# A change to a kernel

A Trainium2 kernel in Tile for eight cores. Each change is traced through the code before it is run; then its result is given, and at the end why.

## The inputs

From the reference program:

~~~python
D_MODEL = 1024
BATCH = 1
SEQ = 2048
DEPTH = 1
D_MIX = D_MODEL
D_LRU = D_MIX // 2
LRU_HEADS = 8
LRU_HEAD_DIM = D_LRU // LRU_HEADS
CONV_WIDTH = 4
LRU_C = 8.0
D_GLA = D_MIX - D_LRU
GLA_HEADS = 4
GLA_DV = D_GLA // GLA_HEADS
GLA_DK = GLA_DV // 2
GLA_GATE_RANK = 16
GLA_GATE_NORM = 16.0
GLA_CHUNK = 64
N_GROUPS = 4
EXPERTS_PER_GROUP = 8
N_EXPERTS = N_GROUPS * EXPERTS_PER_GROUP
TOP_K = 2
D_EXPERT = D_MODEL // 2
MOE_BLOCK = 256
D_IN_PROJ = 2 * D_LRU + 2 * GLA_HEADS * GLA_DK + 2 * D_GLA + GLA_GATE_RANK
EPS = 1e-6
kernel_name = "hybrid_rglru_gla_hmoe_adaln"
_drawn_inputs = setup_float32
def setup_float32(seed: int = 0) -> dict:
    key = jax.random.key(0)
    ks = jax.random.split(key, 32)
    f32 = jnp.float32
    L = DEPTH
    qk = GLA_HEADS * GLA_DK
    def nrm(k, shape, scale):
        return jax.random.normal(k, shape, f32) * scale
    a_c = jax.random.uniform(ks[14], (L, D_LRU), f32, 0.9, 0.999)
    a_base = a_c ** (1.0 / LRU_C)
    lru_lambda = jnp.log(a_base) - jnp.log1p(-a_base)
    return {
        "x": nrm(ks[0], (BATCH, SEQ, D_MODEL), 1.0),
        "c": nrm(ks[1], (BATCH, D_MODEL), 1.0),
        "w_ada": nrm(ks[2], (L, D_MODEL, 6 * D_MODEL), D_MODEL ** -0.5),
        "b_ada": nrm(ks[3], (L, 6 * D_MODEL), 0.02),
        "g_mix": 1.0 + nrm(ks[4], (L, D_MODEL), 0.1),
        "g_ffn": 1.0 + nrm(ks[5], (L, D_MODEL), 0.1),
        "g_final": 1.0 + nrm(ks[6], (D_MODEL,), 0.1),
        "w_in": nrm(ks[7], (L, D_MODEL, D_IN_PROJ), D_MODEL ** -0.5),
        "conv_w": nrm(ks[8], (L, CONV_WIDTH, D_LRU), CONV_WIDTH ** -0.5),
        "conv_b": nrm(ks[9], (L, D_LRU), 0.02),
        "lru_wr": nrm(ks[10], (L, LRU_HEADS, LRU_HEAD_DIM, LRU_HEAD_DIM), LRU_HEAD_DIM ** -0.5),
        "lru_br": nrm(ks[11], (L, D_LRU), 0.02),
        "lru_wi": nrm(ks[12], (L, LRU_HEADS, LRU_HEAD_DIM, LRU_HEAD_DIM), LRU_HEAD_DIM ** -0.5),
        "lru_bi": nrm(ks[13], (L, D_LRU), 0.02),
        "lru_lambda": lru_lambda,
        "gla_wa2": nrm(ks[15], (L, GLA_GATE_RANK, qk), GLA_GATE_RANK ** -0.5),
        "gla_ba": nrm(ks[16], (L, qk), 0.02),
        "gla_gnorm": 1.0 + nrm(ks[17], (L, GLA_DV), 0.1),
        "w_out": nrm(ks[18], (L, D_MIX, D_MODEL), D_MIX ** -0.5),
        "w_coarse": nrm(ks[19], (L, D_MODEL, N_GROUPS), D_MODEL ** -0.5),
        "b_coarse": nrm(ks[20], (L, N_GROUPS), 0.01),
        "w_fine": nrm(ks[21], (L, D_MODEL, N_EXPERTS), D_MODEL ** -0.5),
        "b_fine": nrm(ks[22], (L, N_EXPERTS), 0.01),
        "w_gate": nrm(ks[23], (L, N_EXPERTS, D_MODEL, D_EXPERT), D_MODEL ** -0.5),
        "w_up": nrm(ks[24], (L, N_EXPERTS, D_MODEL, D_EXPERT), D_MODEL ** -0.5),
        "w_down": nrm(ks[25], (L, N_EXPERTS, D_EXPERT, D_MODEL), D_EXPERT ** -0.5),
    }
def setup_float32(seed=0):
    import zlib
    import numpy as np
    out = dict(_drawn_inputs(seed))
    spreads = {}
    factors = {'lru_br': 7.129, 'lru_bi': 4.157, 'gla_ba': 7.774, 'b_coarse': 24.418, 'b_fine': 18.445}
    for name, (base, spread) in spreads.items():
        noise = np.random.default_rng([zlib.crc32(name.encode()), seed]).standard_normal(out[name].shape)
        drawn = base * np.exp(spread * noise) if base else spread * noise
        out[name] = __import__('jax').numpy.asarray(drawn.astype(out[name].dtype))
    for name, factor in factors.items():
        out[name] = (out[name] * factor).astype(out[name].dtype)
    return out
def setup_inputs():
    return {k: jnp.asarray(v).astype(jnp.bfloat16) for k, v in setup_float32(0).items()}
~~~

## The kernel

This version passes the check below. Parts that the changes do not touch are left out, as marked.

~~~python
import numpy as np
import ml_dtypes
from concourse import mybir
import concourse.bass as bass
import concourse.tile as tile
from concourse.replica_groups import get_cc_xor_peer_info
F32 = mybir.dt.float32
BF = mybir.dt.bfloat16
U32 = mybir.dt.uint32
I32 = mybir.dt.int32
ALL = ("core_a", "core_b", "hbm")
G = [list(range(8))]
OP = mybir.AluOpType
ACT = mybir.ActivationFunctionType
AX = mybir.AxisListType
EPS = 1e-6
# ... lines 17 to 22 left out
def kernel(tc, ins, outs):
    nc = tc.nc
    V, A, T, GP, SP = nc.vector, nc.scalar, nc.tensor, nc.gpsimd, nc.sync
# ... lines 26 to 43 left out
    with ExitStack() as es:
        P = es.enter_context(tc.sbuf_pool(name="P", bufs=1))
        D = es.enter_context(tc.tile_pool(name="D", bufs=1, space=bass.MemoryType.DRAM))
# ... lines 47 to 50 left out
        P1 = e1.enter_context(tc.sbuf_pool(name="P1", bufs=1))
# ... lines 52 to 57 left out
        gt1bc, sh2bc, g2bc = bcs3
# ... lines 59 to 73 left out
        ident, trib, gmask = cb[:, 0:128], cb[:, 128:256], cb[:, 256:384]
# ... lines 75 to 84 left out
        A.dma_start(out=cb[:], in_=cst_d[:, :])
        SP.dma_start(out=wada[:, 0:2048], in_=ins["w_ada"][0, :, 0:2048])
        SP.dma_start(out=xt[:, 0], in_=x[bass.ds(pid * 256, 128), :])
        A.dma_start(out=xh[:], in_=x[bass.ds(((pid + 7) % 8) * 256 + 252, 4), :])
# ... lines 89 to 91 left out
        A.dma_start(out=tab[:], in_=table_d[bass.ds(pid, 1), :].broadcast_to([128, 16]))
# ... lines 93 to 95 left out
        for n, k in names[8:]:
            GP.dma_start(out=vrow[off[n]:off[n] + k, :], in_=ins[n].flatten().rearrange("(a p) -> a p", p=128))
# ... lines 98 to 101 left out
        V.memset(segm[:].rearrange("p (n c) -> p n c", c=64)[:, :, 0:1], 0.0)
        sg6 = P.tile([128, 6, 8], F32, name="sg6")
        V.memset(sg6[:], 1.0)
        V.memset(sg6[:, :, 0:1], 0.0)
        iota = P.tile([128, 256], BF, name="iota")
# ... lines 107 to 113 stand in the diff
        x1lo = P.tile([128, 2, 1024], BF, name="x1lo")
        gt2bc = P.tile([128, 1024], F32, name="gt2bc")
        gfin = P.tile([128, 1024], BF, name="gfin")
        mod = P.tile([128, 48], F32, name="mod")
# ... lines 118 to 120 left out
        zt = P1.tile([128, 1024], BF, name="zt")
        V.memset(zt[:], 0.0)
# ... lines 123 to 128 left out
        def spd(dep=None, **kw):
            d_ = SP.dma_start(**kw)
            if sp_last:
                tc.add_manual_dep(d_.ins, sp_last[-1].ins.name, mybir.DependencyInfo(mybir.DependencyClass.NoSync, mybir.DependencyReason.DATA), reason="order")
            if dep is not None:
                after(d_, dep, "pace")
            sp_last.append(d_)
            return d_
        def nosync(later, earlier):
            tc.add_manual_dep(later.ins, earlier.ins.name, mybir.DependencyInfo(mybir.DependencyClass.NoSync, mybir.DependencyReason.DATA), reason="order")
            return later
# ... lines 140 to 149 left out
        with ExitStack() as ep:
            ps = ep.enter_context(tc.psum_pool(name="ps1", bufs=1))
            A.preload_act_table_set(LNEXP)
            cth = P0.tile([128, 1], F32, name="cth")
            A.activation(cth[:], ccol[:], ACT.Exp, scale=-1.0)
            V.tensor_scalar(cth[:], cth[:], 1.0, None, op0=OP.add)
            V.reciprocal(cth[:], cth[:])
            cs = P1.tile([128, 2], BF, name="cs")
            V.tensor_tensor(cs[:, 0:1], cth[:], ccol[:], op=OP.mult)
            V.scalar_tensor_tensor(cs[:, 1:2], cth[:], ccol[:], cs[:, 0:1], op0=OP.mult, op1=OP.subtract)
# ... lines 160 to 166 stand in the diff
            def mod_part(j0, j1, mall, w_, ps, tag, si):
                n = j1 - j0
                pm = ps.tile([128, n, 2], F32, name="pm", tag=tag)
                for j in range(n):
                    T.matmul(pm[:, j, :], lhsT=w_[:, j * 128:(j + 1) * 128], rhs=cs[:], start=True, stop=True)
                V.tensor_reduce(mpart[:, j0:j1], pm[:], axis=AX.X, op=OP.add)
                cc0.remote_dma_broadcast_einops(mall[:], mpart[:, j0:j1], remote_sem=cc0.sems[si], repeat="R p f -> S p R f")
                return cc0.last_trigger
            def mod_sum(j0, j1, mall):
                V.tensor_reduce(mod[:, j0:j1], mall[:].rearrange("p r f -> p f r"), axis=AX.X, op=OP.add)
                return V.tensor_tensor(mod[:, j0:j1], mod[:, j0:j1], vec[:, j0:j1], op=OP.add)
            ss = P0.tile([128, 3], F32, name="ss")
# ... lines 179 to 217 left out
            s4 = P1.tile([128, 4], F32, name="s4")
# ... lines 219 to 241 left out
            for a_, b_ in [(256, 512), (1280, 1536), (1536, 2048)]:
                spd(dep=trig1 if first else None, out=win[:, :, a_:b_], in_=w_in[:, :, a_:b_])
                first = False
                if a_ == 256:
                    for bd, nm in ((bdr, "lru_wr"), (bdi, "lru_wi")):
                        src = ins[nm][0].rearrange("(t h) i j -> h i t j", h=2)
                        spd(out=bd[0:64, :, 0:64], in_=src[0])
                        spd(out=bd[64:128, :, 64:128], in_=src[1])
            wada2 = bcall[:, 0:4].rearrange("p k f -> p (k f)")
            spd(out=wada2, in_=ins["w_ada"][0, :, 2048:6144])
            for a_, b_ in [(1024, 1280), (512, 1024), (2048, 2560)]:
                spd(out=win[:, :, a_:b_], in_=w_in[:, :, a_:b_])
            for q in range(2):
                spd(out=w_out[:, 4 * q:4 * q + 4], in_=ins["w_out"][0].rearrange("(k p) f -> p k f", p=128)[:, 4 * q:4 * q + 4])
            spd(out=wr36[:, :, 0:4], in_=ins["w_coarse"][0].rearrange("(k p) f -> p k f", p=128))
            spd(out=wr36[:, :, 4:36], in_=ins["w_fine"][0].rearrange("(k p) f -> p k f", p=128))
            spd(out=b36[:, 0:4], in_=ins["b_coarse"])
            spd(out=b36[:, 4:36], in_=ins["b_fine"])
# ... lines 260 to 266 stand in the diff
            ps = ep.enter_context(tc.psum_pool(name="ps2", bufs=6))
            pacc = ep.enter_context(tc.psum_pool(name="pacc", bufs=1))
            last_mm = [None]
            def proj(c0, n, h0=4):
                p = ps.tile([128, 260], F32, name="pp", tag="t")
                for k in range(8):
                    last_mm[0] = T.matmul(p[0:n, 0:260 - h0], lhsT=win[:, k, c0:c0 + n], rhs=hT[:, k, h0:260], start=(k == 0), stop=(k == 7))
                return p
            tsum = M.tile([128, 4], F32, name="tsum")
# ... lines 276 to 321 left out
            V.tensor_copy(bl[:], bc4[:, :, :, 63:64].squeeze(3))
            bdif = M.tile([128, 2, 4, 64], F32, name="bdif")
            for j in range(2):
                V.tensor_tensor(bdif[:, j], bl[:, j].unsqueeze(2).to_broadcast([128, 4, 64]), bc4[:, j], op=OP.subtract)
            ekl = M.tile([128, 2, 256], F32, name="ekl")
            A.activation(ekl[:], bdif[:].rearrange("p j n c -> p j (n c)"), ACT.Exp, scale=1.0 / 16)
            dn = M.tile([128, 2, 4], F32, name="dn")
            A.activation(dn[:], bl[:], ACT.Exp, scale=1.0 / 16)
            eb = M.tile([128, 2, 256], F32, name="eb")
            enb = M.tile([128, 2, 256], F32, name="enb")
            A.activation(enb[:], bcum[:], ACT.Exp, scale=-1.0 / 16)
            bcs = M.tile([128, 2, 5], F32, name="bcs")
# ... lines 334 to 341 stand in the diff
            lx_proj(2)
            lx_conv(1)
            lx_gate(0)
            lx_proj(3)
# ... lines 346 to 349 left out
            trig2 = mod_part(16, 48, mall2, wada2, ps, "t", 1)
# ... lines 351 to 374 left out
            for a in range(2):
# ... lines 376 to 378 left out
                dst = kkm[:, a].rearrange("p (j q) (b c) -> p j (q b) c", q=2, c=64)[:, :, 0:4:3, :]
                V.tensor_copy(dst, pk[:])
            for q in range(2):
# ... lines 382 to 384 left out
                V.tensor_tensor(e2[:, qq], e2[:, qq], th[:, qq], op=OP.subtract)
                A.activation(e2[:, qq], e2[:, qq], ACT.Exp, scale=0.5)
            for j, p in enumerate((pk0, pk1)):
                V.tensor_tensor(kd[:, j], p[:, 0:256], enb[:, j], op=OP.mult)
            st = M.tile([128, 4, 2, 128], F32, name="st")
            Lb = M.tile([128, 2, 4, 128], BF, name="Lb")
            pkv = [pacc.tile([128, 4, 128], F32, name=f"pkv{j}") for j in range(2)]
            for n in range(4):
                a, hf = n // 2, (n % 2) * 64
                for j in range(2):
                    for q in range(2):
                        h = 2 * j + q
# ... lines 397 to 403 stand in the diff
                        V.scalar_tensor_tensor(dst, st[:, n - 1, j], dn[:, j, n:n + 1], pkv[n % 2][:, (n // 2) * 2 + j], op0=OP.mult, op1=OP.add)
            for q in range(2):
                qq = slice(2 * q, 2 * q + 2)
                V.scalar_tensor_tensor(u[:, qq], u[:, qq], 0.5, e2[:, qq], op0=OP.mult, op1=OP.mult)
# ... lines 408 to 418 stand in the diff
            for n in range(1, 4):
                A.copy(Lb[:, :, n], st[:, n - 1])
            A.activation(eb[:], bcum[:], ACT.Exp, scale=1.0 / 16)
            qd = M.tile([128, 4, 256], BF, name="qd")
            qdd = M.tile([128, 4, 256], BF, name="qdd")
            GP.memset(qd[:], 0.0)
            GP.memset(qdd[:], 0.0)
# ... lines 426 to 440 left out
            def dv(i_):
                if dvl:
                    nosync(i_, dvl[-1])
                dvl.append(i_)
                return i_
            tpre = nosync(A.preload_act_table_set("exp_and_others"), gy_last)
            for h in range(4):
                p = proj(2048 + h * 128, 128)
                gt_last = nosync(A.activation(gt_[:, h], p[:, 0:256], ACT.Tanh, scale=0.5), tpre)
                dv(V.scalar_tensor_tensor(gs[:, h], gt_[:, h], 1.0, p[:, 0:256], op0=OP.add, op1=OP.mult))
            sh = [128, 6, 8]
            mk = tab[:, 0:8].unsqueeze(1).to_broadcast(sh)
# ... lines 453 to 459 stand in the diff
            scm = M.tile([128, 2, 4, 128], BF, name="scm")
            pscs = []
            for a in range(2):
                psc = ps.tile([128, 4, 128], F32, name="psc", tag="t")
                for h in range(4):
                    T.matmul(psc[:, h], lhsT=kd[:, h // 2, a * 128:(a + 1) * 128], rhs=qd[:, h, a * 128:(a + 1) * 128], start=True, stop=True)
                pscs.append(psc)
            def mask_sc(a):
                dv(V.tensor_tensor(scm[:, a], pscs[a][:], gmask.unsqueeze(1).to_broadcast([128, 4, 128]), op=OP.mult))
            mask_sc(0)
            dv(V.tensor_tensor(wts[:], wts[:], mk, op=OP.mult))
            hin = M.tile([128, 4], F32, name="hin")
# ... lines 472 to 481 stand in the diff
            mhl = M.tile([128, 2, 32], BF, name="mhl")
            V.tensor_copy(mhl[:, 0], mod[:, 16:48])
# ... lines 484 to 494 stand in the diff
            def wtiles(pool, i):
                return tuple(pool.tile([128, 8, 512], BF, name=f"sw{m}{i}") for m in "gu") + (pool.tile([128, 4, 1024], BF, name=f"swd{i}"),)
            def load_w(dst, src, dep=None):
                if len(wloads) > 1:
# ... lines 499 to 501 left out
                d_ = spd(dep=dep, out=dst, in_=src)
                if dep2 is not None:
                    after(d_, dep2, "window")
                wloads.append(d_)
            wloads = []
            def load_static(i, which, dep=None):
                for q in which:
                    dst, src = sww[i][q], (wg_all, wu_all, wd_all)[q]
                    load_w(dst[:], src[:, bass.ds(pid * 4 + i, 1)].squeeze(1), dep)
            sww = [wtiles(WT, 0), [WT.tile([128, 8, 512], BF, name=f"sw{m}1") for m in "gu"]]
            load_static(0, (0, 1, 2))
            load_static(1, (0, 1))
            GP.tensor_scalar(gs[:], gs[:], col("gla_gnorm"), 0.5, op0=OP.mult, op1=OP.mult)
            def mod_rows(i, dst):
                for hf in range(2):
# ... lines 517 to 526 stand in the diff
                j = h // 2
                dst = dsts[h]
                for a in range(2):
                    T.matmul(dst[:, a * 128:(a + 1) * 128], lhsT=vt[:, a, h * 128:(h + 1) * 128], rhs=scm[:, a, h], start=True, stop=False)
# ... lines 531 to 537 stand in the diff
                dv(V.tensor_tensor_scan(hl[:, t], aa[:, t], u[:, t], hin[:, t:t + 1], op0=OP.mult, op1=OP.add))
                GP.tensor_tensor(mixin[:, t], hl[:, t], gy[:, t], op=OP.mult)
            def norm_head(h):
# ... lines 541 to 563 stand in the diff
        rt = PB.tile([128, 2, 4], F32, name="rt")
# ... lines 565 to 574 stand in the diff
            h2hi = C.tile([128, 2, 1024], BF, name="h2hi")
            h2lo = C.tile([128, 2, 1024], BF, name="h2lo")
            h2T = [C.tile([128, 8, 128], BF, name=f"h2T{i}") for i in range(2)]
            jk = C.tile([128, 1024], BF, name="jk")
            ss2 = C.tile([128, 2, 2], F32, name="ss2")
            rs2 = C.tile([128, 2], F32, name="rs2")
            lg = C.tile([128, 2, 36], F32, name="lg")
            pw = [[pw_.tile([128, 512], F32, name=f"pw{a}{hf}") for hf in range(2)] for a in range(2)]
            def wout(a, hf, k0, k1):
                for k in range(k0, k1):
                    T.matmul(pw[a][hf][:], lhsT=mixin[:, k, a * 128:(a + 1) * 128], rhs=w_out[:, k, hf * 512:(hf + 1) * 512], start=(k == 0), stop=(k == 7))
            def x1_mul(a, hf):
                sl = slice(hf * 512, (hf + 1) * 512)
                dv(V.tensor_tensor(x1[:, a, sl], pw[a][hf][:], gt1bc[:, sl], op=OP.mult))
            def x1_add(a, hf, E=V):
                sl = slice(hf * 512, (hf + 1) * 512)
                i_ = E.tensor_tensor(x1[:, a, sl], x1[:, a, sl], xt[:, a, sl], op=OP.add)
# ... lines 592 to 601 stand in the diff
                    dv(V.scalar_tensor_tensor(h2f[:, a, sl], x1[:, a, sl], rs2[:, a:a + 1], g2bc[:, sl], op0=OP.mult, op1=OP.mult))
                    dv(V.tensor_tensor(h2f[:, a, sl], h2f[:, a, sl], sh2bc[:, sl], op=OP.add))
                    A.copy(h2hi[:, a, sl], h2f[:, a, sl])
            def send(cc, a):
                cc.remote_dma_broadcast_einops(h_d[a * 1024:(a + 1) * 1024, :].rearrange("(r p) d -> p r d", r=8), h2hi[:, a],
                                               remote_sem=cc.sems[a], repeat="R p d -> S p R d")
            def route(a):
                n = 2 if a else 1
                pts = [ps.tile([128, 8, 128], BF, name=f"pt2{q}", tag="t") for q in range(2)]
                for hf in range(n):
                    w_ = 8 // n
                    sl = slice(hf * w_ * 128, (hf + 1) * w_ * 128)
                    ks = slice(hf * w_, (hf + 1) * w_)
                    if a:
                        dv(V.tensor_tensor(h2lo[:, a, sl], h2f[:, a, sl], h2hi[:, a, sl], op=OP.subtract))
                    else:
                        GP.tensor_tensor(h2lo[:, a, sl], h2f[:, a, sl], h2hi[:, a, sl], op=OP.subtract)
                    for q, src in enumerate((h2hi, h2lo)):
                        for k in range(hf * w_, (hf + 1) * w_):
                            T.transpose(pts[q][:, k], src[:, a, k * 128:(k + 1) * 128], ident)
# ... lines 622 to 628 stand in the diff
                    for k in range(8):
                        T.matmul(pl[:], lhsT=h2T[q][:, k], rhs=wr36[:, k], start=False, stop=(k == 7 and q == 1))
                V.tensor_copy(lg[:, a], pl[:])
            cc = e2s.enter_context(tc.collective(replica_groups=G, shared_outs=[h_d[:], rall[:]], sems=3))
            for a in range(2):
                for k0 in (0, 4):
                    for hf in range(2):
                        wout(a, hf, k0, k0 + 4)
# ... lines 637 to 646 stand in the diff
            stat(1)
            norm2(1)
            send(cc, 1)
            route(0)
            route(1)
            cm = C.tile([128, 2, 1], F32, name="cm")
            V.tensor_reduce(cm[:].squeeze(2), lg[:, :, 0:4], axis=AX.X, op=OP.max)
            ce = C.tile([128, 2, 4], F32, name="ce")
            V.tensor_tensor(ce[:], lg[:, :, 0:4], cm[:].to_broadcast([128, 2, 4]), op=OP.subtract)
            oh = C.tile([128, 2, 4], F32, name="oh")
            for a in range(2):
                V.tensor_scalar(oh[:, a], lg[:, a, 0:4], cm[:, a], -1e30, op0=OP.is_lt, op1=OP.mult)
# ... lines 659 to 664 left out
            for a in range(2):
                V.tensor_tensor(fm[:, a].rearrange("p (g e) -> p g e", g=4), lg[:, a, 4:36].rearrange("p (g e) -> p g e", g=4),
                                oh[:, a].unsqueeze(2).to_broadcast([128, 4, 8]), op=OP.add)
# ... lines 668 to 670 left out
            dv = C.tile([128, 2], F32, name="dv")
            V.tensor_tensor(dv[:].unsqueeze(2), mx[:, :, 1:2], mx[:, :, 0:1], op=OP.subtract)
            dv_exp = A.activation(dv[:], dv[:], ACT.Exp)
            den = C.tile([128, 2], F32, name="den")
            V.scalar_tensor_tensor(den[:], dv[:], 1.0, cs_[:], op0=OP.add, op1=OP.mult)
            V.reciprocal(rt[:, :, 2:3].squeeze(2), den[:])
            rt_last = V.tensor_tensor(rt[:, :, 3:4], rt[:, :, 2:3], dv[:].unsqueeze(2), op=OP.mult)
            cc.remote_dma_broadcast_einops(rall[:], rt[:].rearrange("p a f -> p (a f)"), remote_sem=cc.sems[2], repeat="R p f -> S p R f")
# ... lines 679 to 687 stand in the diff
            wk = e3s.enter_context(tc.sbuf_pool(name="wk", bufs=2))
# ... lines 689 to 695 stand in the diff
            thr = Q.tile([128, 16], F32, name="thr")
            vals = Q.tile([128, 2, 16, 4, 5], BF, name="vals")
            V.scalar_tensor_tensor(idv[:, 0], tab[:, 9:10].to_broadcast([128, 4]), 4.0, iota[:, 0:4], op0=OP.mult, op1=OP.add)
            V.tensor_scalar(sid[:], iota[:, 0:4], 8.0, tab[:, 9:10], op0=OP.mult, op1=OP.add)
            V.tensor_scalar(dummy[:], iotap[:], 2048.0, -1.0, op0=OP.add, op1=OP.mult)
            V.tensor_scalar(thr[:], iota[:, 0:16], float(S2), float(S1), op0=OP.mult, op1=OP.add)
            for v in range(2):
                V.tensor_copy(vals[:, v, :, :, 0], iotap[:].unsqueeze(2).to_broadcast([128, 16, 4]))
                for a in range(2):
                    V.tensor_copy(vals[:, v, a:16:2, :, 1], iota[:, a * 8:a * 8 + 8].unsqueeze(2).to_broadcast([128, 8, 4]))
                V.memset(vals[:, v, :, :, 4:5], 1.0)
            ra = rall[:].rearrange("p r (a f) -> p (r a) f", a=2)
            def keys(v, base):
                idb = idv[:, v].unsqueeze(1).to_broadcast([128, 16, 4])
                sh = [128, 16, 4]
# ... lines 711 to 717 stand in the diff
                V.tensor_tensor(mb[:], m1[:], m2[:], op=OP.add)
                pr = psm.tile(sh, F32, name="prk", tag="s")
                T.matmul(pr[:], lhsT=trib, rhs=mb[:], start=True, stop=False)
                for t in range(15):
                    T.matmul(pr[:, t + 1:16], lhsT=ones[:], rhs=mb[:, t:t + 1].to_broadcast([128, 15 - t, 4]), start=False, stop=(t == 14))
                V.tensor_tensor(m1[:], m1[:], ra[:, :, 2:3].to_broadcast(sh), op=OP.mult)
                V.tensor_tensor(m2[:], m2[:], ra[:, :, 3:4].to_broadcast(sh), op=OP.mult)
                V.tensor_tensor(m1[:], m1[:], m2[:], op=OP.add)
                V.tensor_copy(vals[:, v, :, :, 2], m1[:])
                V.tensor_tensor(vals[:, v, :, :, 3], m1[:], vals[:, v, :, :, 2], op=OP.subtract)
                V.scalar_tensor_tensor(rkf[:], pr[:], 1.0, mb[:], op0=OP.add, op1=OP.mult)
                if base is None:
                    V.tensor_scalar(rks[:], rkf[:], -1.0, None, op0=OP.add)
                else:
                    V.scalar_tensor_tensor(rks[:], rkf[:], -1.0, base[:].unsqueeze(1).to_broadcast(sh), op0=OP.add, op1=OP.subtract)
                return rks
            gat = [None, 0, None, None, None]
            gm = Q.tile([1, 8], F32, name="gm")
            gu_last = [None]
# ... lines 737 to 747 stand in the diff
                        nosync(gat[3], dep)
                l = Q.tile([128, 8], F32, name=f"lst{v}{i}{s}")
                gi = Q.tile([128, 1], U32, name=f"gi{v}{i}{s}")
                si = Q.tile([128, 1], U32, name=f"si{v}{i}{s}")
                A.copy(l[:, 0:5], p[:, 0:5])
                A.activation(gi[:], l[:, 1:2], ACT.Identity, scale=128.0, bias=l[:, 0:1])
# ... lines 754 to 756 left out
                V.scalar_tensor_tensor(si[:], l[:, 1:2], 128.0, l[:, 5:6], op0=OP.mult, op1=OP.add)
                xg = w_out[:, gat[1] % 8]
                gat[1] += 1
                gat[0] = GP.indirect_dma_start(out=xg, out_offset=None, in_=h_d[:], in_offset=bass.IndirectOffsetOnAxis(ap=gi[:], axis=0))
                gat[4] = nosync(GP.memset(gm[:], 0.0), gat[0])
                return l, si, xg
            def trans(lst, xgT, s, first=False):
                pt = psm.tile([128, 8, 128], BF, name="pxg")
# ... lines 765 to 772 stand in the diff
            def gate_up(xgT, n, wg, wu):
                nn = n * 128
                hid = wk.tile([128, 4, 128], BF, name="hid")
                fpb = 512 // nn
                for f0 in range(0, 4, fpb):
                    pg = pgu.tile([128, fpb, nn], F32, name="pg_", tag="pg")
                    pu = pgu.tile([128, fpb, nn], F32, name="pu_", tag="pu")
                    for (w, p) in ((wg, pg), (wu, pu)):
                        for f in range(fpb):
                            for k in range(8):
                                gu_last[0] = T.matmul(p[:, f], lhsT=w[:, k, (f0 + f) * 128:(f0 + f + 1) * 128], rhs=xgT[:, k, 0:nn], start=(k == 0), stop=(k == 7))
# ... lines 784 to 787 left out
            def down(lst, s, hid, wd, spread=False):
                l, si, _ = lst
                ye = wk.tile([128, 1024], BF, name="ye")
                for hf in range(2):
                    p = pd.tile([128, 512], F32, name="pd_")
                    for f in range(4):
                        T.matmul(p[:], lhsT=hid[:, f, s * 128:(s + 1) * 128], rhs=wd[:, f, hf * 512:(hf + 1) * 512], start=(f == 0), stop=(f == 3))
                    sl = slice(hf * 512, (hf + 1) * 512)
                    if spread:
                        yf = wk.tile([128, 512], F32, name="yf")
                        A.activation(yf[:], p[:], ACT.Copy, scale=l[:, 6:7])
# ... lines 799 to 806 stand in the diff
                for q in which:
                    load_w(sww[r][q][:], (wg_all, wu_all, wd_all)[q][:, bass.ds(ers[r], 1)].squeeze(1), dep)
            ers = {}
            esi = Q.tile([128, 4], I32, name="esi")
            tot = Q.tile([128, 1], I32, name="tot")
            base = Q.tile([128, 4], F32, name="base")
            def plan():
                sh = [128, 16, 32]
                io32 = iota[:, 0:32].unsqueeze(1).to_broadcast(sh)
                oh1 = Q.tile(sh, BF, name="oh1")
                oh2 = Q.tile(sh, BF, name="oh2")
                nosync(V.tensor_tensor(oh1[:], io32, ra[:, :, 0:1].to_broadcast(sh), op=OP.is_equal), gat[2])
# ... lines 819 to 845 left out
            def trans2(lst, first=False):
                xgT = wk.tile([128, 8, 128], BF, name="xgT")
# ... lines 848 to 850 left out
            rks = keys(0, None)
# ... lines 852 to 889 left out
            for a in range(8):
                nosync(A.copy(bcall[:, a], x1hi[:, 0]), silu_last[0])
            tv = nc.values_load(tot[0:1, 0:1], min_val=0, max_val=48)
            with tc.If(tv > 24):
                load_dyn(3, (0, 1, 2))
                lst = pair(3, rko)
                xgT = trans2(lst)
                hid = gate_up(xgT, 1, sww[3][0], sww[3][1])
                down(lst[0], 0, hid, sww[3][2])
        ePB.close()
        with ExitStack() as e4s:
            Z = e4s.enter_context(tc.sbuf_pool(name="Z", bufs=1))
# ... lines 902 to 913 stand in the diff
            pf = [[ps.tile([128, 512], F32, name=f"pf{a}{h}") for h in range(2)] for a in range(2)]
            for a in range(2):
                for hf in range(2):
# ... lines 917 to 930 stand in the diff
                    ln_(rs[:], ss[:, 1:2], silu_last[0], bias=rs[:])
                else:
                    A.activation(rs[:], ss[:, 1:2], ACT.Ln, bias=rs[:])
                A.activation(rs[:], rs[:], ACT.Exp, scale=-0.5)
                fin = Z.tile([128, 1024], BF, name=f"fin{a}")
                for hf in range(2):
                    sl = slice(hf * 512, (hf + 1) * 512)
                    V.scalar_tensor_tensor(fin[:, sl], pf[a][hf][:], rs[:], gfin[:, sl], op0=OP.mult, op1=OP.mult)
                    si_ = 2 * a + hf
                    for arm in tc.SwitchCoreId([mybir.EngineType.Pool, mybir.EngineType.SP]):
                        r = arm.logical % 8
                        if r == 0:
# ... lines 943 to 947 left out
                            cg.wait_inc(cg.sems[si_], n, acquire=[evs[a][:, :, sl]])
                            SP.dma_start(out=outv[a][:, 0, sl], in_=fin[:, sl])
                            SP.dma_start(out=outv[a][:, 1:8, sl], in_=evs[a][:, 1:8, sl])
                        else:
                            peer = get_cc_xor_peer_info(arm.logical, r, node_id_4=arm.node_id_4)
                            cg.remote_dma(evs[a][:, r, sl], fin[:, sl], remote_sem=cg.sems[si_], pid=peer.peer_pid, routing_id=peer.peer_routing_id,
                                          dma_engine_mask=peer.peer_dma_mask)
~~~

## The check

Each version is built for the chip and then run in the instruction-level simulator with its race detector on. The run must end, and the outputs must be finite and agree with the reference within bounds. A version can fail by a data race, a semaphore race, a deadlock, NaN or inf, wrong values, a read of memory that it has not written, or a refusal by the build. The simulator fills memory that was never written with NaN and refuses most reads of bytes that still belong to an earlier tile. Tile gives a tile its slot at its first write; tiles of one tag take their slots in the order in which the code first writes them, while other ready work may be reordered; a deadlock over slots is found when the kernel is built.

## Change 1, to the kernel above

~~~diff
--- before.py
+++ after.py
@@ -107,7 +107,7 @@
         iotap = P.tile([128, 1], F32, name="iotap")
         GP.iota(iota[:], pattern=[[1, 256]], base=0, channel_multiplier=0, allow_small_or_imprecise_dtypes=True)
         GP.iota(iotap[:], pattern=[[0, 1]], base=0, channel_multiplier=1, allow_small_or_imprecise_dtypes=True)
-        y_d = D.tile([2176, 1024], BF, name="y_d")
+        y_ds = [D.tile([2176, 512], BF, name=f"y_d{i}") for i in range(2)]
         h_d = D.tile([2048, 1024], BF, name="h_d")
         vec = P.tile([128, nvec], F32, name="vec")
         x1hi = P.tile([128, 2, 1024], BF, name="x1hi")
@@ -160,7 +160,8 @@
             ptv = ps.tile([128, 128], BF, name="ptv")
             mpart = P1.tile([128, 48], F32, name="mpart")
             mall1 = P1.tile([128, 8, 16], F32, name="mall1")
-            payall = P1.tile([128, 8, 266], F32, name="payall")
+            payall = P1.tile([128, 8, 138], F32, name="payall")
+            payb = payall[:, :, 0:128].bitcast(BF)
             mall2 = P1.tile([128, 8, 32], F32, name="mall2")
             ecc = e1.enter_context(ExitStack())
             cc0 = ecc.enter_context(tc.collective(replica_groups=G, shared_outs=[mall1[:], mall2[:], payall[:]], sems=3))
@@ -260,7 +261,8 @@
             spd(out=gfin[:], in_=ins["g_final"].unsqueeze(0).broadcast_to([128, 1024]))
             def zero_y(lo, hi, dep=None):
                 for i in range(lo, hi):
-                    spd(dep=dep, out=y_d[i * 512:(i + 1) * 512, :].rearrange("(a p) d -> p a d", p=128), in_=zt[:].unsqueeze(1).to_broadcast([128, 4, 1024]))
+                    for y_d in y_ds:
+                        spd(dep=dep, out=y_d[i * 512:(i + 1) * 512, :].rearrange("(a p) d -> p a d", p=128), in_=zt[:, 0:512].unsqueeze(1).to_broadcast([128, 4, 512]))
             zero_y(0, 1)
         M = e1.enter_context(tc.sbuf_pool(name="M", bufs=1))
         with ExitStack() as ep:
@@ -334,8 +336,9 @@
             V.memset(bcs[:], 0.0)
             for j in range(2):
                 V.tensor_tensor_scan(bcs[:, j, 1:5], ones[:, 0:4], bl[:, j], 0.0, op0=OP.mult, op1=OP.add)
-            pay = M.tile([128, 266], F32, name="pay")
-            V.tensor_scalar(pay[:, 256:258], bcs[:, :, 4:5].squeeze(2), 1.0 / 16, None, op0=OP.mult)
+            pay = M.tile([128, 138], F32, name="pay")
+            payo = pay[:, 0:128].bitcast(BF)
+            V.tensor_scalar(pay[:, 128:130], bcs[:, :, 4:5].squeeze(2), 1.0 / 16, None, op0=OP.mult)
             dd = M.tile([128, 2, 5], F32, name="dd")
             A.activation(dd[:], bcs[:], ACT.Exp, scale=1.0 / 16)
             lx_conv(0)
@@ -397,7 +400,7 @@
                         T.matmul(pkv[n % 2][:, (n // 2) * 2 + j], lhsT=kkm[hf:hf + 64, a, h], rhs=vt[hf:hf + 64, a, h * 128:(h + 1) * 128], start=(q == 0), stop=(q == 1))
             for n in range(4):
                 for j in range(2):
-                    dst = st[:, n, j] if n < 3 else pay[:, j * 128:(j + 1) * 128]
+                    dst = st[:, n, j] if n < 3 else payo[:, j * 128:(j + 1) * 128]
                     if n == 0:
                         V.tensor_copy(dst, pkv[n % 2][:, (n // 2) * 2 + j])
                     else:
@@ -408,11 +411,12 @@
             hl = M.tile([128, 4, 256], F32, name="hl")
             for t in range(4):
                 V.tensor_tensor_scan(hl[:, t], aa[:, t], u[:, t], 0.0, op0=OP.mult, op1=OP.add)
-            V.tensor_copy(pay[:, 262:266], hl[:, :, 255:256].squeeze(2))
-            V.scalar_tensor_tensor(pay[:, 258:262], tsum[:], 256.0, s4[:], op0=OP.add, op1=OP.mult)
+            V.tensor_copy(pay[:, 134:138], hl[:, :, 255:256].squeeze(2))
+            V.scalar_tensor_tensor(pay[:, 130:134], tsum[:], 256.0, s4[:], op0=OP.add, op1=OP.mult)
             cc0.remote_dma_broadcast_einops(payall[:], pay[:], remote_sem=cc0.sems[2], repeat="R p f -> S p R f")
             zero_y(2, 4, cc0.last_trigger)
-            spd(out=y_d[2048:2176, :], in_=zt[:])
+            for y_d in y_ds:
+                spd(out=y_d[2048:2176, :], in_=zt[:, 0:512])
             cc0.wait_inc(cc0.sems[1], 16, acquire=[mall2[:]])
             cc0.wait_inc(cc0.sems[2], 16, acquire=[payall[:]])
             ecc.close()
@@ -453,7 +457,7 @@
             lm = M.tile(sh, F32, name="lm")
             cl = M.tile(sh, F32, name="cl")
             wts = M.tile(sh, F32, name="wts")
-            dv(V.tensor_tensor(lm[:], payall[:, :, 256:262].rearrange("p r f -> p f r"), mk, op=OP.mult))
+            dv(V.tensor_tensor(lm[:], payall[:, :, 128:134].rearrange("p r f -> p f r"), mk, op=OP.mult))
             dv(V.tensor_tensor_scan(cl[:].rearrange("p f r -> p (f r)"), sg6[:].rearrange("p f r -> p (f r)"), lm[:].rearrange("p f r -> p (f r)"), 0.0, op0=OP.mult, op1=OP.add))
             dv(V.tensor_tensor(cl[:], cl[:, :, 7:8].to_broadcast(sh), cl[:], op=OP.subtract))
             wexp = nosync(A.activation(wts[:], cl[:], ACT.Exp), nosync(A.preload_act_table_set(LNEXP), gt_last))
@@ -472,10 +476,10 @@
             hp = M.tile([128, 4, 8], F32, name="hp")
             sin = M.tile([128, 2, 128], F32, name="sin")
             sinb = M.tile([128, 2, 128], BF, name="sinb")
-            dv(V.tensor_scalar(sin[:, 0], payall[:, 0, 0:128], wts[:, 0, 0:1], None, op0=OP.mult))
+            dv(V.tensor_scalar(sin[:, 0], payb[:, 0, 0:128], wts[:, 0, 0:1], None, op0=OP.mult))
             for r in range(1, 7):
                 dst = sin[:, 0] if r < 6 else sinb[:, 0]
-                dv(V.scalar_tensor_tensor(dst, payall[:, r, 0:128], wts[:, 0, r:r + 1], sin[:, 0], op0=OP.mult, op1=OP.add))
+                dv(V.scalar_tensor_tensor(dst, payb[:, r, 0:128], wts[:, 0, r:r + 1], sin[:, 0], op0=OP.mult, op1=OP.add))
             mask_sc(1)
             dv(mod_sum(16, 48, mall2))
             V.scalar_tensor_tensor(mod[:, 32:40], mod[:, 32:40], 1.0, col("g_ffn", 0, 8), op0=OP.add, op1=OP.mult)
@@ -484,11 +488,11 @@
             V.tensor_tensor(mhl[:, 1], mod[:, 16:48], mhl[:, 0], op=OP.subtract)
             pr7 = st[:].rearrange("p n j c -> p (n j) c")[:, 0:7]
             for r in range(7):
-                wlast = A.activation(pr7[:, r], payall[:, r, 128:256], ACT.Copy, scale=wts[:, 1, r:r + 1])
+                wlast = A.activation(pr7[:, r], payb[:, r, 128:256], ACT.Copy, scale=wts[:, 1, r:r + 1])
             dv(V.tensor_tensor(pr7[:, 0:3], pr7[:, 0:3], pr7[:, 4:7], op=OP.add))
             dv(V.tensor_tensor(pr7[:, 0:2], pr7[:, 0:2], pr7[:, 2:4], op=OP.add))
             dv(V.tensor_tensor(sinb[:, 1], pr7[:, 0], pr7[:, 1], op=OP.add))
-            dv(V.tensor_tensor(hp[:], wts[:, 2:6, :], payall[:, :, 262:266].rearrange("p r f -> p f r"), op=OP.mult))
+            dv(V.tensor_tensor(hp[:], wts[:, 2:6, :], payall[:, :, 134:138].rearrange("p r f -> p f r"), op=OP.mult))
             dv(V.tensor_reduce(hin[:], hp[:], axis=AX.X, op=OP.add))
             ewin.close()
             WT = es.enter_context(tc.sbuf_pool(name="WT", bufs=1, side="right", reuse_waits="tile"))
@@ -517,10 +521,12 @@
                     p = ps.tile([128, 4, 128], F32, name="pbc", tag="t")
                     for j in range(4):
                         for q in range(2):
-                            T.matmul(p[:, j], lhsT=mhl[:, q, i * 8 + hf * 4 + j:i * 8 + hf * 4 + j + 1].to_broadcast([128, 128]), rhs=ident,
-                                     start=(q == 0), stop=(q == 1))
+                            mm_ = T.matmul(p[:, j], lhsT=mhl[:, q, i * 8 + hf * 4 + j:i * 8 + hf * 4 + j + 1].to_broadcast([128, 128]), rhs=ident,
+                                           start=(q == 0), stop=(q == 1))
+                            if j == q == 0:
+                                nosync(mm_, last_mm[0])
                     c_ = A.copy(dst[:, hf * 512:(hf + 1) * 512], p[:].rearrange("p j c -> p (j c)"))
-                    nosync(c_, wlast)
+                    nosync(c_, ro_last[0])
             osq = M.tile([128, 4, 256], BF, name="osq")
             dsts = [po[h // 2][:].rearrange("p n c -> p (n c)")[:, (h % 2) * 256:(h % 2) * 256 + 256] for h in range(4)]
             def out_head(h):
@@ -531,7 +537,7 @@
                     for n in (2 * a, 2 * a + 1):
                         if n > 0:
                             T.matmul(dst[:, n * 64:(n + 1) * 64], lhsT=Lb[:, j, n], rhs=qd[:, h, n * 64:(n + 1) * 64], start=False, stop=False)
-                    T.matmul(dst[:, a * 128:(a + 1) * 128], lhsT=sinb[:, j], rhs=qdd[:, h, a * 128:(a + 1) * 128], start=False, stop=True)
+                    last_mm[0] = T.matmul(dst[:, a * 128:(a + 1) * 128], lhsT=sinb[:, j], rhs=qdd[:, h, a * 128:(a + 1) * 128], start=False, stop=True)
                 A.activation(osq[:, h], dst, ACT.Square)
                 dv(V.tensor_tensor(gs[:, h], gs[:, h], dst, op=OP.mult))
             def lru_out(t):
@@ -541,23 +547,18 @@
                 pq = ps.tile([128, 256], F32, name="pq", tag="t")
                 T.matmul(pq[:], lhsT=ones[:], rhs=osq[:, h], start=True, stop=True)
                 A.activation(ro[:, h], pq[:], ACT.Ln, scale=1.0 / 128, bias=EPS)
-                A.activation(ro[:, h], ro[:, h], ACT.Exp, scale=-0.5)
+                ro_last[0] = A.activation(ro[:, h], ro[:, h], ACT.Exp, scale=-0.5)
                 dv(V.tensor_tensor(mixin[:, 4 + h], gs[:, h], ro[:, h], op=OP.mult))
             ro = gt_
-            out_head(0)
-            out_head(1)
-            mod_rows(0, gt1bc)
-            lru_out(0)
-            lru_out(1)
-            out_head(2)
-            out_head(3)
-            mod_rows(2, g2bc)
-            lru_out(2)
-            lru_out(3)
+            ro_last = [None]
+            for t in range(4):
+                lru_out(t)
+            for h in range(4):
+                out_head(h)
             for h in range(4):
                 norm_head(h)
-                if h < 2:
-                    mod_rows((1, 3)[h], (sh2bc, gt2bc)[h])
+            for i, dst in ((0, gt1bc), (2, g2bc), (1, sh2bc), (3, gt2bc)):
+                mod_rows(i, dst)
         e1.close()
         ePB = es.enter_context(ExitStack())
         PB = ePB.enter_context(tc.sbuf_pool(name="PB", bufs=1, reuse_waits="tile"))
@@ -565,10 +566,9 @@
         rall = PB.tile([128, 8, 8], F32, name="rall")
         sww[1].append(PB.tile([128, 4, 1024], BF, name="swd1"))
         sww += [wtiles(PB, i) for i in range(2, 4)]
-        load_static(1, (2,))
         with ExitStack() as e2s:
+            ps = e2s.enter_context(tc.psum_pool(name="ps3", bufs=4, reuse_waits="tile"))
             pw_ = e2s.enter_context(tc.psum_pool(name="pw", bufs=1, reuse_waits="tile"))
-            ps = e2s.enter_context(tc.psum_pool(name="ps3", bufs=4, reuse_waits="tile"))
             C = e2s.enter_context(tc.sbuf_pool(name="C", bufs=1, side="right"))
             x1 = C.tile([128, 2, 1024], F32, name="x1")
             h2f = C.tile([128, 2, 1024], F32, name="h2f")
@@ -592,10 +592,13 @@
                 if E is V:
                     dv(i_)
                 A.activation(jk[:, sl], x1[:, a, sl], ACT.Square, scale=1.0 / 32, accum_out=ss2[:, a, hf:hf + 1])
+                if hf == 1:
+                    dv(V.tensor_scalar(rs2[:, a:a + 1], ss2[:, a, 0:1], EPS, None, op0=OP.add))
             def stat(a):
-                dv(V.tensor_scalar(rs2[:, a:a + 1], ss2[:, a, 0:1], EPS, None, op0=OP.add))
                 A.activation(rs2[:, a:a + 1], ss2[:, a, 1:2], ACT.Ln, bias=rs2[:, a:a + 1])
-                A.activation(rs2[:, a:a + 1], rs2[:, a:a + 1], ACT.Exp, scale=-0.5)
+                r_ = A.activation(rs2[:, a:a + 1], rs2[:, a:a + 1], ACT.Exp, scale=-0.5)
+                rs_last.append(r_)
+            rs_last = []
             def norm2(a):
                 for hf in range(2):
                     sl = slice(hf * 512, (hf + 1) * 512)
@@ -622,7 +625,7 @@
                         if a and q:
                             dv(V.tensor_copy(h2T[q][:, ks], pts[q][:, ks]))
                         else:
-                            A.copy(h2T[q][:, ks], pts[q][:, ks])
+                            nosync(A.copy(h2T[q][:, ks], pts[q][:, ks]), rs_last[1])
                 pl = ps.tile([128, 36], F32, name="pl", tag="t")
                 T.matmul(pl[:], lhsT=ones[0:1, :], rhs=b36[:], start=True, stop=False)
                 for q in range(2):
@@ -637,10 +640,10 @@
             for hf in range(2):
                 x1_mul(0, hf)
                 x1_add(0, hf)
+            stat(0)
+            norm2(0)
             x1_mul(1, 0)
             x1_add(1, 0, GP)
-            stat(0)
-            norm2(0)
             send(cc, 0)
             x1_mul(1, 1)
             x1_add(1, 1)
@@ -679,9 +682,10 @@
             cc.wait_inc(cc.sems[2], 16, acquire=[rall[:]])
             for a in range(2):
                 cc.wait_inc(cc.sems[a], 16, acquire=[h_d[:]])
+            x1l = nosync(V.memset(cm[:, 0], 0.0), rt_last)
             for a in range(2):
                 nosync(A.copy(x1hi[:, a], x1[:, a]), dv_exp)
-                x1l = nosync(V.tensor_tensor(x1lo[:, a], x1[:, a], x1hi[:, a], op=OP.subtract), rt_last)
+                nosync(GP.tensor_tensor(x1lo[:, a], x1[:, a], x1hi[:, a], op=OP.subtract), cc.last_trigger)
         evs = [w_out, bcall]
         with ExitStack() as e3s:
             Q = e3s.enter_context(tc.sbuf_pool(name="Q", bufs=1))
@@ -689,7 +693,8 @@
             psm = e3s.enter_context(tc.psum_pool(name="psm", bufs=1))
             pgu = e3s.enter_context(tc.psum_pool(name="pgu", bufs=2))
             pd = e3s.enter_context(tc.psum_pool(name="pd", bufs=2))
-            load_static(2, (0, 1), x1l)
+            load_static(1, (2,), x1l)
+            load_static(2, (0, 1))
             idv = Q.tile([128, 2, 4], F32, name="idv")
             sid = Q.tile([128, 4], F32, name="sid")
             dummy = Q.tile([128, 1], F32, name="dummy")
@@ -711,7 +716,7 @@
                 m1 = Q.tile(sh, F32, name=f"m1{v}")
                 m2 = Q.tile(sh, F32, name=f"m2{v}")
                 mb = Q.tile(sh, BF, name=f"mb{v}")
-                rks = Q.tile(sh, BF, name=f"rks{v}")
+                rks = Q.tile(sh, F32, name=f"rks{v}")
                 rkf = Q.tile(sh, F32, name=f"rkf{v}")
                 V.tensor_tensor(m1[:], ra[:, :, 0:1].to_broadcast(sh), idb, op=OP.is_equal)
                 V.tensor_tensor(m2[:], ra[:, :, 1:2].to_broadcast(sh), idb, op=OP.is_equal)
@@ -737,11 +742,11 @@
             def make_list(rks, v, i, s, dep=None):
                 p = psm.tile([128, 8], F32, name="plist", tag="s")
                 eqs = wk.tile([128, 16, 128], BF, name="eqs")
-                np_ = 2 if (v, i) == (0, 0) else 1
-                for q in range(np_):
-                    t0, n = q * 16 // np_, 16 // np_
-                    gat[2] = V.tensor_tensor(eqs[:, t0:t0 + n], iota[:, s * 128:(s + 1) * 128].unsqueeze(1).to_broadcast([128, n, 128]),
-                                             rks[:, t0:t0 + n, i:i + 1].to_broadcast([128, n, 128]), op=OP.is_equal)
+                for t in range(16):
+                    E = GP if (v, i) == (0, 0) and t % 4 == 3 else V
+                    e_ = E.tensor_scalar(eqs[:, t], iota[:, 0:128], rks[:, t, i:i + 1], None, op0=OP.is_equal)
+                    if E is V:
+                        gat[2] = e_
                 for t in range(16):
                     gat[3] = T.matmul(p[:, 0:5], lhsT=eqs[:, t], rhs=vals[:, v, t, i, :], start=(t == 0), stop=(t == 15))
                     if t == 0 and dep is not None:
@@ -765,8 +770,8 @@
                 for k in range(8):
                     T.transpose(pt[:, k], lst[2][:, k * 128:(k + 1) * 128], ident)
                 if first:
-                    A.copy(xgT[:, 0:4, s * 128:(s + 1) * 128], pt[:, 0:4])
-                    V.tensor_copy(xgT[:, 4:8, s * 128:(s + 1) * 128], pt[:, 4:8])
+                    for q in range(4):
+                        A.copy(xgT[:, 2 * q:2 * q + 2, s * 128:(s + 1) * 128], pt[:, 2 * q:2 * q + 2])
                 else:
                     A.copy(xgT[:, :, s * 128:(s + 1) * 128], pt[:])
             silu_last = [None]
@@ -799,8 +804,8 @@
                         GP.tensor_tensor(ye[:, sl], yf[:], gt2bc[:, sl], op=OP.mult)
                     else:
                         V.scalar_tensor_tensor(ye[:, sl], p[:], l[:, 6:7], gt2bc[:, sl], op0=OP.mult, op1=OP.mult)
-                GP.indirect_dma_start(out=y_d[:], out_offset=bass.IndirectOffsetOnAxis(ap=si[:], axis=0), in_=ye[:], in_offset=None,
-                                      compute_op=OP.add)
+                    GP.indirect_dma_start(out=y_ds[hf][:], out_offset=bass.IndirectOffsetOnAxis(ap=si[:], axis=0), in_=ye[:, sl], in_offset=None,
+                                          compute_op=OP.add)
             def load_dyn(r, which, dep=None):
                 if r not in ers:
                     ers[r] = SP.value_load(esi[0:1, r:r + 1], min_val=0, max_val=31)
@@ -902,12 +907,12 @@
             ps = e4s.enter_context(tc.psum_pool(name="ps5", bufs=1))
             rec = [[Z.tile([128, 8, 512], BF, name=f"rec{a}{hf}") for hf in range(2)] for a in range(2)]
             with tc.collective(replica_groups=G, shared_outs=[r_[:] for q_ in rec for r_ in q_], sems=4) as cc:
-                for a in range(2):
-                    for hf in range(2):
-                        cc.remote_dma_broadcast_einops(rec[a][hf][:], y_d[a * 1024:(a + 1) * 1024, hf * 512:(hf + 1) * 512].rearrange("(s p) d -> s p d", s=8),
+                for hf in range(2):
+                    for a in range(2):
+                        cc.remote_dma_broadcast_einops(rec[a][hf][:], y_ds[hf][a * 1024:(a + 1) * 1024, :].rearrange("(s p) d -> s p d", s=8),
                                                        remote_sem=cc.sems[2 * a + hf], rearrange="R S p d -> S p R d")
-                for a in range(2):
-                    for hf in range(2):
+                for hf in range(2):
+                    for a in range(2):
                         cc.wait_inc(cc.sems[2 * a + hf], 16, acquire=[rec[a][hf][:]])
             cg = e4s.enter_context(tc.collective(replica_groups=G, shared_outs=[evs[0][:], evs[1][:]], sems=4, stream="gather"))
             outv = out[0].rearrange("(r a p) d -> a p r d", r=8, a=2)
@@ -917,14 +922,23 @@
                     for src in (x1hi, x1lo):
                         mm = T.matmul(pf[a][hf][:], lhsT=ident, rhs=src[:, a, hf * 512:(hf + 1) * 512], start=(src is x1hi), stop=False)
             warm(ps.tile([128, 256], F32, name="pwarm"), 26, mm)
-            for a in range(2):
-                ss = Z.tile([128, 2], F32, name=f"ss{a}")
-                junk = Z.tile([128, 512], F32, name=f"junk{a}")
-                for hf in range(2):
+            sss = [Z.tile([128, 2], F32, name=f"ss{a}") for a in range(2)]
+            for hf in range(2):
+                for a in range(2):
+                    if hf and a:
+                        continue
                     p = pf[a][hf]
                     for r in range(8):
                         T.matmul(p[:], lhsT=ident, rhs=rec[a][hf][:, r], start=False, stop=(r == 7))
-                    A.activation(junk[:], p[:], ACT.Square, scale=1.0 / 32, accum_out=ss[:, hf:hf + 1])
+                    junk = Z.tile([128, 512], F32, name="junk")
+                    A.activation(junk[:], p[:], ACT.Square, scale=1.0 / 32, accum_out=sss[a][:, hf:hf + 1])
+            for a in range(2):
+                ss = sss[a]
+                if a:
+                    p = pf[1][1]
+                    for r in range(8):
+                        T.matmul(p[:], lhsT=ident, rhs=rec[1][1][:, r], start=False, stop=(r == 7))
+                    A.activation(junk[:], p[:], ACT.Square, scale=1.0 / 32, accum_out=ss[:, 1:2])
                 rs = Z.tile([128, 1], F32, name=f"rs{a}")
                 V.tensor_scalar(rs[:], ss[:, 0:1], EPS, None, op0=OP.add)
                 if a == 0:
~~~

### Trace

1. The hunks in order.
   - y_d [2176,1024] becomes y_ds, two [2176,512] DRAM tiles.
   - payall goes from 266 to 138 F32 columns, with the bf16 view payb.
   - zero_y loops over both y_ds.
   - pay gets 138 columns and the bf16 view payo; the n == 3 state goes to payo. Tail offsets become 128, 130, 134, and so do the reads.
   - mod_rows moves behind norm_head, with edges to last_mm[0] and ro_last[0]; lru_out goes first.
   - load_static(1,(2,)) moves into e3s; ps3 opens before pw.
   - The rs2 add moves into x1_add; rs_last is added; norm2(0) comes earlier.
   - x1l becomes a memset of cm; x1lo goes to GP.
   - rks becomes F32; eqs is built by 16 tensor_scalar ops, some on GP.
   - The first trans copies four times on A.
   - The scatter is split per hf.
   - The final exchange and sums are reordered; junk becomes one tag.

2. Payload layout. `pay[:, 0:128].bitcast(BF)` gives 256 bf16 in 512 bytes; j = 0 fills 0:128 and j = 1 fills 128:256. Tail: 128:130 holds the gla decay sums, 130:134 `tsum`/`s4`, 134:138 the last `hl` column; 2 + 4 + 4 + 128 = 138. Is any column unwritten? None. The receiver reads 128:134 as six fields (wts 0..5) and 134:138 for hp, which matches. `payb[:, r, 128:256]` is half j = 1, row stride 276 bf16 = 552 bytes, even. Every F32 word under the view is sent by the same `pay[:]` broadcast and guarded by `acquire=[payall[:]]`, with count 16 unchanged.

3. Are bf16 payload operands legal? payo and payall are SBUF. The outputs come from V.tensor_copy (n == 0 only, into st) and scalar_tensor_tensor, one PSUM input plus SBUF input. Narrow writes are a PSUM matter, not an SBUF one. Precision: the state is summed from up to seven bf16 values and then rounded to `sinb`, already bf16, so the added error is about one bf16 rounding per rank. That is comparable to the existing rounding.

4. Zeroing. zero_y(0,1): i = 0 covers rows 0:512 of both halves, [128,4,512] against `zt[:, 0:512]` broadcast the same. zero_y(2,4) covers 1024:2048; rows 2048:2176 are [128,512] each. Rows 512:1024 need a zero_y(1,2), which stands in left-out lines and, if it calls zero_y, now covers both halves. The loop variable inside zero_y is local, so no capture problem exists.

5. Scatter. `out=y_ds[hf][:]`, `in_=ye[:, sl]`: row width 512 on both sides, the index still a token row or a dummy row ≥ 2048, distinct per partition as before. Could hf = 0's scatter see a half-written ye? It reads ye[:, 0:512], which its own iteration wrote; the tracked dependency covers it. hf = 1 writes the other columns. Accumulating DMAs on the same bytes must wait for each other, as the Trainium skill (DMA: Bandwidth & Descriptors) warns; both go to one tracked tile y_ds[hf], so later scatters are ordered by Tile. The two halves are different tensors.

6. mod_rows. Is `last_mm[0]` set? out_head stores the last sinb matmul, and all four heads run before mod_rows. ro_last[0] is set by norm_head(3). Slots: tag "t" has 6; order of first writes is pq 0..3, then pbc 0..7. pbc 6 needs pbc 0 released by its A.copy, which waits for ro_last[0]; that needs pq 3, already earlier in tag order, and osq 3, which needs only out_head. No loop forms. The first matmul alone carries the edge; the others share the pbc bank and follow in queue order.

7. Does out_head's bank sharing change? Heads 0 and 1 share po[0], and each (h, a) group has start=True, which clears the bank's bits. Each group ends with the sinb matmul before the next starts in code, and Tile keeps accesses to one tensor's bank in queue order. The diff leaves this sequence as it was and only names the last matmul. The four lru_out calls in front add V and GP work and no PE write.

8. e2s order. ps3 with 4 slots and pw with 4 tiles make 8 banks; only the positions swap, and `reuse_waits="tile"` guards the earlier owners. rs2: x1_add(0,1) writes EPS + ss2[:,0,0]; ss2[:,0,0] was written by x1_add(0,0). For a = 1, x1_add(1,0,GP) writes ss2[:,1,0] before x1_add(1,1), which reads it for rs2. stat then reads rs2. Is `rs_last[1]` present when route(0) runs? stat(0) and stat(1) both precede route(0), so the index exists. stat(1) needs pw only, never ps3 slots, so waiting copies cannot starve it.

9. dv chain. Edges point to earlier instructions in code. `dv` is rebound to a tile later; the last calls through the function are in route(1), before that. The new nosync on x1l does not call dv.

10. cm memset and x1lo. `cm[:, 0]` is [128,1] in SBUF; cm's last readers are V ops before, and the write is ordered behind rt_last. x1lo on GP reads x1 and x1hi, both SBUF, with the A.copy as tracked producer; GP touches no PSUM there. An edge to `cc.last_trigger` points backward.

11. x1l depends on rt_last, which of the loads in the spd chain needs only ones that stand earlier, so the spd chain cannot close a cycle. Window lines 499 to 501 are left out.

12. eqs. `iota[:, 0:128]` replaces s*128: is s ever 1? xgT and hid are 128 columns wide in trans2 and gate_up, and the visible down uses s = 0; a second half would not fit. The pair code is left out, but the printed shapes allow only s = 0. Scalars are F32 now, [128,1] per partition, so rank equality is exact and -1 marks absent. For t = 0..15 on (0,0), GP takes 3, 7, 11, 15; gat[2] is then t = 14 on V, used only as an ordering point. Every eqs[:, t] has a writer before matmul t reads it, under tracked dependency across GP and V.

13. First trans: q = 0..3 copy 0:2, 2:4, 4:6, 6:8; all eight columns are written.

14. Final part. rec[a][hf] and sem 2a+hf pair the same in issue and wait, with the same order on every core. y_ds[hf] rows a*1024 give [8,128,512]. Sums: (0,0), (1,0), (0,1), then stats for a = 0, then pf[1][1] before a = 1's stats. Each bank gets its eight matmuls exactly once, and stop at r = 7. ss columns: sss[0] and sss[1] both get column 0 at hf = 0; column 1 comes at (0,1) and in the a = 1 branch. junk: three tiles pass through one slot, each released after its Square, all on A; the third is reused as the same live tile.

15. Space: payall shrinks by 4 KiB per partition, rks grows by 256 bytes in total, junk shrinks. No sum is needed.

16. Weighing. No fault has been followed to the end. The riskiest new access is the split accumulating scatter into y_ds, closed by `out=y_ds[hf][:]` on tracked tiles with `in_=ye[:, sl]` just written; next is the bf16 view of payall, closed by `acquire=[payall[:]]`. What remains is unseen code around make_list's s. The forecast is a pass.

Verdict before the run: it passes the check (chance of passing: 80 in 100).

### Result

The version passed the check.

## Why change 1 passed

A near version produced NaN or inf:

~~~text
concourse.bass_interp.WorkerFailure: Worker process crashed during simulation: 1 (exit code 1), 2 (exit code 1), 3 (exit code 1), 4 (exit code 1), 5 (exit code 1), 6 (exit code 1), 7 (exit code 1), 8 (exit code 1)
Worker 1 raised bass_rust.NonfiniteError: pay_459 has 1 nan elements, 0.0028306159420289855%
(The other workers' errors are in this exception's `raised`, and on stderr.)
~~~

From that version to this one (the hunks that bear on the fault; 3 others are left out):

~~~diff
--- before.py
+++ after.py
@@ -161,6 +161,6 @@
             mpart = P1.tile([128, 48], F32, name="mpart")
             mall1 = P1.tile([128, 8, 16], F32, name="mall1")
-            payall = P1.tile([128, 8, 276], BF, name="payall")
-            payf = payall[:, :, 256:276].bitcast(F32)
+            payall = P1.tile([128, 8, 138], F32, name="payall")
+            payb = payall[:, :, 0:128].bitcast(BF)
             mall2 = P1.tile([128, 8, 32], F32, name="mall2")
             ecc = e1.enter_context(ExitStack())
@@ -337,7 +337,7 @@
             for j in range(2):
                 V.tensor_tensor_scan(bcs[:, j, 1:5], ones[:, 0:4], bl[:, j], 0.0, op0=OP.mult, op1=OP.add)
-            pay = M.tile([128, 276], BF, name="pay")
-            pf_ = pay[:, 256:276].bitcast(F32)
-            V.tensor_scalar(pf_[:, 0:2], bcs[:, :, 4:5].squeeze(2), 1.0 / 16, None, op0=OP.mult)
+            pay = M.tile([128, 138], F32, name="pay")
+            payo = pay[:, 0:128].bitcast(BF)
+            V.tensor_scalar(pay[:, 128:130], bcs[:, :, 4:5].squeeze(2), 1.0 / 16, None, op0=OP.mult)
             dd = M.tile([128, 2, 5], F32, name="dd")
             A.activation(dd[:], bcs[:], ACT.Exp, scale=1.0 / 16)
@@ -401,5 +401,5 @@
             for n in range(4):
                 for j in range(2):
-                    dst = st[:, n, j] if n < 3 else pay[:, j * 128:(j + 1) * 128]
+                    dst = st[:, n, j] if n < 3 else payo[:, j * 128:(j + 1) * 128]
                     if n == 0:
                         V.tensor_copy(dst, pkv[n % 2][:, (n // 2) * 2 + j])
@@ -412,6 +412,6 @@
             for t in range(4):
                 V.tensor_tensor_scan(hl[:, t], aa[:, t], u[:, t], 0.0, op0=OP.mult, op1=OP.add)
-            V.tensor_copy(pf_[:, 6:10], hl[:, :, 255:256].squeeze(2))
-            V.scalar_tensor_tensor(pf_[:, 2:6], tsum[:], 256.0, s4[:], op0=OP.add, op1=OP.mult)
+            V.tensor_copy(pay[:, 134:138], hl[:, :, 255:256].squeeze(2))
+            V.scalar_tensor_tensor(pay[:, 130:134], tsum[:], 256.0, s4[:], op0=OP.add, op1=OP.mult)
             cc0.remote_dma_broadcast_einops(payall[:], pay[:], remote_sem=cc0.sems[2], repeat="R p f -> S p R f")
             zero_y(2, 4, cc0.last_trigger)
~~~

The packed payload could most easily break in the type under which its bytes are read. Each `pay` row mixes 256 bf16 state values with ten float32 words, and `cc0.remote_dma_broadcast_einops(payall[:], pay[:], ...)` reads the whole tile under its declared dtype.

The near version declared `pay` as `[128, 276]` BF and wrote the tails through `pf_`. Each tail word then also counts as two bf16 elements. Its low half is arbitrary mantissa bits, and a pattern with exponent bits all ones and a nonzero fraction is a bf16 NaN. The message gives "1 nan elements, 0.0028306159420289855%" of `pay_459`. 128 × 276 = 35328 elements, and 1/35328 is that percentage, so the tile was counted as bf16. The reader is likely the broadcast; the message names no instruction.

`pay = M.tile([128, 138], F32, name="pay")` with `payo = pay[:, 0:128].bitcast(BF)` prevents this. Tail words are read as the finite floats written. A word holding two states takes its sign, exponent and top fraction bits from the upper bf16, so it is finite whenever that state is.

The deciding rule, that an operand read which is tested for finiteness is tested in the dtype of the view through which it is read, is settled from the simulator's source; `pay[:]` takes no bitcast, so here that is the declared dtype, and the message's count of elements agrees. A same-dtype copy moves the same bytes, so harm on a chip is not indicated; not run.

The trace in hindsight. Steps 2 and 3 settled layout, coverage and precision of the packed payload, and the result bears them out. Neither asked whether the mixed words stay finite under the dtype the broadcast reads, which is the risk the near run shows, so the forecast rested partly on an untested point.

Step 12 is false in "-1 marks absent" as a general statement: with a base, `rks` is (0 − 1) − base, so the mark is −1 − base; it is always −1 only where base is None, as in `keys(0, None)`.

Step 4 (rows 512:1024), step 5 (distinct indices), step 10 (all readers of `cm`), step 11 (window edges) and step 12 (`s` always 0) leaned on left-out lines. The pass shows no failure from them, and that in the simulator only.

To carry over. When one tile is packed with two dtypes through `bitcast`, check the bit patterns under the dtype by which each whole-tile read sees them: float32 words read as bf16 can show NaN in their low halves, while pairs of finite bf16 values read as float32 stay finite.
